# A change to a kernel

A Trainium2 kernel in Tile. Each change is traced through the code before it is run; then its result is given, and at the end why.

## The inputs

From the reference program:

~~~python
D_MODEL = 1024
BATCH = 1
SEQ = 1024
DEPTH = 1
GLA_HEADS = 4
GLA_DK = D_MODEL // 2 // GLA_HEADS
GLA_DV = D_MODEL // GLA_HEADS
GLA_RANK = 16
GLA_GATE_NORM = 16.0
GDN_HEADS = 8
GDN_DK = D_MODEL // GDN_HEADS
GDN_DV = D_MODEL // GDN_HEADS
CONV_K = 4
CHUNK = 64
D_FF = 4 * D_MODEL
EPS = 1e-6
GLA_QK = GLA_HEADS * GLA_DK
GLA_V = GLA_HEADS * GLA_DV
GDN_QK = GDN_HEADS * GDN_DK
GDN_V = GDN_HEADS * GDN_DV
GDN_CONV_DIM = 2 * GDN_QK + GDN_V
IN_WIDTHS = (GLA_QK, GLA_QK, GLA_V, GLA_V, GLA_RANK,
             GDN_CONV_DIM, GDN_V, GDN_HEADS, GDN_HEADS,
             D_MODEL, D_MODEL)
IN_DIM = 2 * GLA_QK + 2 * GLA_V + GLA_RANK + GDN_CONV_DIM + GDN_V + 2 * GDN_HEADS + 2 * D_MODEL
kernel_name = 'hybrid_gla_gdn_gated_merge_block'
_drawn_inputs = setup_inputs
def setup_inputs(seed: int = 0) -> dict:
    key = jax.random.key(seed)
    ks = jax.random.split(key, 24)
    L, D = DEPTH, D_MODEL
    f32 = jnp.float32
    def nrm(k, shape, scale):
        return jax.random.normal(k, shape, f32) * scale
    def gain(k, n):
        return 1.0 + 0.02 * jax.random.normal(k, (L, n), f32)
    dt = jnp.exp(jax.random.uniform(ks[13], (L, GDN_HEADS), f32, np.log(1e-3), np.log(1e-1)))
    return {
        'x': jax.random.normal(ks[0], (BATCH, SEQ, D), f32),
        'c': jax.random.normal(ks[1], (BATCH, D), f32),
        'ada_w': nrm(ks[2], (L, D, 6 * D), D ** -0.5),
        'ada_b': nrm(ks[3], (L, 6 * D), 0.02),
        'pre_mix_w': gain(ks[4], D),
        'post_mix_w': gain(ks[5], D),
        'pre_mlp_w': gain(ks[6], D),
        'post_mlp_w': gain(ks[7], D),
        'w_in': nrm(ks[8], (L, D, IN_DIM), D ** -0.5),
        'gla_w_lr': nrm(ks[9], (L, GLA_RANK, GLA_QK), GLA_RANK ** -0.5),
        'gla_b_lr': nrm(ks[10], (L, GLA_QK), 0.1),
        'gla_onorm_w': gain(ks[11], GLA_DV),
        'gdn_conv_w': nrm(ks[12], (L, CONV_K, GDN_CONV_DIM), CONV_K ** -0.5),
        'gdn_a_log': jnp.log(jax.random.uniform(ks[14], (L, GDN_HEADS), f32, 1.0, 16.0)),
        'gdn_dt_bias': dt + jnp.log(-jnp.expm1(-dt)),
        'gdn_onorm_w': gain(ks[15], GDN_DV),
        'w_branch_gla': nrm(ks[16], (L, GLA_V, D), GLA_V ** -0.5),
        'w_branch_gdn': nrm(ks[17], (L, GDN_V, D), GDN_V ** -0.5),
        'w_out': nrm(ks[18], (L, D, D), D ** -0.5),
        'mlp_w1': nrm(ks[19], (L, D, D_FF), D ** -0.5),
        'mlp_w2': nrm(ks[20], (L, D_FF, D), D_FF ** -0.5),
    }
def setup_inputs(seed=0):
    import zlib
    import numpy as np
    out = dict(_drawn_inputs(seed))
    spreads = {}
    factors = {'pre_mix_w': 3.241,
     'post_mix_w': 4.996,
     'pre_mlp_w': 19.06,
     'post_mlp_w': 24.034,
     'gla_onorm_w': 31.208,
     'gdn_onorm_w': 32.409,
     'gla_b_lr': 3.012}
    for name, (base, spread) in spreads.items():
        noise = np.random.default_rng([zlib.crc32(name.encode()), seed]).standard_normal(out[name].shape)
        drawn = base * np.exp(spread * noise) if base else spread * noise
        out[name] = __import__('jax').numpy.asarray(drawn.astype(out[name].dtype))
    for name, factor in factors.items():
        out[name] = (out[name] * factor).astype(out[name].dtype)
    return out
~~~

## The kernel

This version passes the check below. Parts that the changes do not touch are left out, as marked.

~~~python
from contextlib import ExitStack, nullcontext
import concourse.bass as bass
import concourse.tile as tile
from concourse import mybir
from concourse.masks import make_identity
from concourse._compat import with_exitstack
F32 = mybir.dt.float32
F32R = mybir.dt.float32r
I32 = mybir.dt.int32
U32 = mybir.dt.uint32
AF = mybir.ActivationFunctionType
ALU = mybir.AluOpType
PSUM = bass.MemoryType.PSUM
DRAM = bass.MemoryType.DRAM
D = 1024
S = 1024
NT = 8
EPS = 1e-6
C_AQ, C_AK, C_AV, C_AG, C_LR = 0, 512, 1024, 2048, 3072
C_DQ, C_DK, C_DV, C_DG, C_BETA, C_DA, C_MA, C_MD = 3088, 4112, 5136, 6160, 7184, 7192, 7200, 8224
N4, NWT, NHD, NSL = 30, 8, 4, 2
class InOrder:
    def __init__(self, tc, engine):
        self.tc, self.engine, self.strict, self.last = tc, engine, False, None
    def __getattr__(self, name):
        fn = getattr(self.engine, name)
        if not self.strict:
            return fn
        def call(*args, **kw):
            with self.tc.issue_after(self.last) if self.last else nullcontext():
                r = fn(*args, **kw)
            self.last = r.ins
            return r
        return call
@with_exitstack
def block_kernel(ctx: ExitStack, tc: tile.TileContext, x, c, ada_w, ada_b, pre_mix_w, post_mix_w,
# ... lines 37 to 41 left out
    w_out, mlp_w1, mlp_w2, out = w_out[0], mlp_w1[0], mlp_w2[0], out[0]
    cp = ctx.enter_context(tc.tile_pool(name="cp", bufs=1))
    sm = ctx.enter_context(tc.tile_pool(name="sm", bufs=3))
    w4 = ctx.enter_context(tc.tile_pool(name="w4", bufs=1))
    rp = ctx.enter_context(tc.tile_pool(name="rp", bufs=2))
    pm = ctx.enter_context(tc.tile_pool(name="pm", bufs=2, space=PSUM))
    pa = ctx.enter_context(tc.tile_pool(name="pa", bufs=4, space=PSUM))
    dr = ctx.enter_context(tc.tile_pool(name="dr", bufs=1, space=DRAM))
    V, A, G, T = engines = [InOrder(tc, e) for e in (nc.vector, nc.scalar, nc.gpsimd, nc.tensor)]
    DMA, ST = nc.sync, nc.scalar
    uid, last = [0], {}
    def nm(p):
        uid[0] += 1
        return f"{p}{uid[0]}"
    tag_bufs = {"w4": N4, "wt": NWT, "hd": NHD, "sl": NSL}
    def t4(shape=(128, 1024), dt=F32, p="t", tag="w4"):
        return w4.tile(list(shape), dt, tag=tag, name=nm(p), bufs=tag_bufs[tag])
    def pmt():
        return pm.tile([128, 1024], F32, tag="pm", name=nm("pm"))
    def pat(shape=(128, 512)):
        return pa.tile(list(shape), F32, tag="pa", name=nm("pa"))
    def dump(name, src, dst=None):
        if dbg and name in dbg:
            DMA.dma_start(dbg[name] if dst is None else dst(dbg[name]), src)
    def rsqrt(v, n):
        if n == 64:
            r, t = t4((128, n), p="rs"), t4((128, n), p="rt")
        else:
            r, t = small(n, "rs"), small(n, "rt")
        V.tensor_scalar(t.bitcast(I32), v.bitcast(I32), 1, None, ALU.logical_shift_right)
        V.tensor_scalar(r.bitcast(I32), t.bitcast(I32), -1.0, float(0x5F3759DF), ALU.mult, ALU.add)
        V.tensor_scalar(v, v, -0.5, None, ALU.mult)
        for _ in range(3):
            if n == 1:
                V.scalar_tensor_tensor(t, r, r, v, ALU.mult, ALU.mult)
            else:
                V.tensor_mul(t, r, r)
                V.tensor_mul(t, t, v)
            last["rs"] = V.scalar_tensor_tensor(r, t, 1.5, r, ALU.add, ALU.mult).ins
        return r
    def small(n, p="s", bufs=3, dt=F32):
        return sm.tile([128, n], dt, tag=f"{p}{n}", name=nm(p), bufs=bufs)
# ... lines 84 to 90 left out
        A.activation(t, ps, AF.Tanh, scale=0.5)
        for h_ in (slice(0, 512), slice(512, 1024)):
# ... lines 93 to 95 left out
        A.activation(dst, src, AF.Tanh, scale=0.5)
# ... lines 97 to 105 left out
    for src, n in ((c, 8), (ada_b, 48), (pre_mix_w, 8), (pre_mlp_w, 8), (post_mix_w, 8), (post_mlp_w, 8), (gla_b_lr, 4),
                   (gla_onorm_w, 2), (gdn_onorm_w, 1)):
# ... lines 108 to 116 left out
        for dst, src in smalls[2 * i:2 * i + 2]:
            with tc.issue_after(last["ld"]):
                last["ld"] = DMA.dma_start(dst, src).ins
    ident = cp.tile([128, 128], F32, name="ident")
# ... lines 121 to 126 left out
    raw_lba = rp.tile([128, 8, 32], F32, tag="raw", name=nm("raw"))
# ... lines 128 to 131 left out
    sh2 = cp.tile([128, 8], F32, name="sh2")
    am2 = cp.tile([128, 8], F32, name="am2")
    bm1 = cp.tile([128, 8], F32, name="bm1")
    def load_w(w, c0, n=256):
        raw = rp.tile([128, 8, n], F32, tag="raw", name=nm("raw"))
# ... lines 137 to 139 left out
        e.strict = True
# ... lines 141 to 152 left out
    ps = pat()
# ... lines 154 to 168 left out
        for kp in range(4):
# ... lines 170 to 209 left out
    banks = [pat() for _ in range(4)]
    for _ in range(2):
        ps = pmt()
# ... lines 213 to 220 left out
        banks = [pat() for _ in range(4)]
# ... lines 222 to 260 left out
        def get(k, hf, lo):
            t = L[k] if lo else H[k]
            return t[:, hf * 512:(hf + 1) * 512]
# ... lines 264 to 267 left out
    def at(dt, fn):
        agenda.append((clock[0] + dt, len(agenda) + uid[0] * 100000, fn))
        agenda.sort(key=lambda e: e[:2])
        uid[0] += 1
# ... lines 272 to 276 left out
    def tick():
        clock[0] += 1
        run_due()
    def flush():
        while agenda:
            tick()
    def conv_w_tile(raw_ap, shape, tag="wt", E=G):
        wH = t4(shape, F32R, "wH", tag)
        wL = t4(shape, F32R, "wL", tag)
        A.copy(wH, raw_ap)
        E.tensor_tensor(wL, raw_ap, wH.bitcast(F32), ALU.subtract)
        return wH, wL
    def load_raw(w, c0, n=256):
        return raws0.pop(c0, None) or load_w(w, c0, n)
    def mm3(ps_ap, wh, wl, xh, xl, first, end):
        T.matmul(ps_ap, wh, xh, start=first, stop=False)
        T.matmul(ps_ap, wh, xl, start=False, stop=False)
        last["pe"] = T.matmul(ps_ap, wl, xh, start=False, stop=end).ins
    def dense_k(ps, wH, wL, rhs, k):
        for (wt, lo) in ((wH, 0), (wH, 1), (wL, 0)):
# ... lines 297 to 308 left out
        for w, c0, n, kt, E in plan:
# ... lines 310 to 321 left out
    def dense_b(rhs):
        wH, wL = next_w()
        ps = pmt()
# ... lines 325 to 329 left out
        for _ in range(n):
            yield dense_b(rhs)
    def first_tiles():
# ... lines 333 to 335 left out
        raw = load_raw(w_in, C_DK)
        wH, wL = [t4((128, 8, 128), F32R, "w0", "wt") for _ in range(2)]
        A.copy(wH, raw)
        pl, pk = pmt(), pmt()
        def mm(k, lo, parts="lk"):
            for part in parts:
                for hf in range(2):
                    hs_ = slice(hf * 512, (hf + 1) * 512)
                    st, sp, r_ = k == 0 and lo == 0, k == 7 and lo == 1, h_rhs(k, hf, lo)
# ... lines 345 to 352 left out
        for _ in range(WARM):
# ... lines 354 to 376 left out
        for part in "lk":
# ... lines 378 to 381 left out
        sb = t4((64, 1024), p="lba")
# ... lines 383 to 416 left out
        bt, at = sb64("bt"), sb64("at")
# ... lines 418 to 431 left out
        A.activation(e, e, AF.Exp, scale=-1.0)
# ... lines 433 to 453 left out
        ps = pat()
        for i, src in enumerate((beta, gc, kse)):
# ... lines 456 to 471 left out
        A.activation(y, ps, AF.Copy, scale=ccol[:, 3 * 24 + ct:3 * 24 + ct + 1])
# ... lines 473 to 485 left out
    def blocks(dst, src, rows=range(0, 128, 32)):
# ... lines 487 to 489 left out
    def token_sums(sq, dst, dt, add=0.0):
        z = {}
        def part(hf):
            if not hf:
                z["t"], z["r"] = t4(p="sqt"), small(32, "sqr", 2)
            h_ = slice(hf * 512, (hf + 1) * 512)
            V.transpose(z["t"][:, h_], sq[:, h_])
            V.reduce_sum(z["r"][:, hf * 16:(hf + 1) * 16], r3(z["t"][:, h_], 16), axis=mybir.AxisListType.X)
# ... lines 498 to 506 left out
    def gdn_k(h, ps, dt):
        k = silu_half(conv(ps, 8 + h))
        ktok = t4(p="ktok")
        def tr(hf):
            pt = pat()
            for i in range(4):
                T.transpose(pt[:, i * 128:(i + 1) * 128], k[:, (hf * 4 + i) * 128:(hf * 4 + i + 1) * 128], ident)
            for i in range(4):
                j = hf * 4 + i
                A.activation(ktok[:, j * 128:(j + 1) * 128], pt[:, i * 128:(i + 1) * 128], AF.Square,
                             accum_out=ssK[:, h * 8 + j:h * 8 + j + 1])
            A.copy(ktok[:, hf * 512:(hf + 1) * 512], pt)
            if hf:
                ST.dma_start(kt_d[h], ktok)
# ... lines 521 to 536 left out
    def gdn_A(h, kT, dt):
        dt_ = Dk.pop(h)
        a0 = t4(p="a0")
        def gram(hf):
            pt = pat()
# ... lines 542 to 562 left out
        ps = pat()
# ... lines 564 to 567 left out
    def solve():
# ... lines 569 to 583 left out
        for j in range(1, 63):
            n = 63 - j
            row = X[j // RB][:, j % RB, j + 1:]
            ops, off = [], 0
# ... lines 588 to 607 left out
    def gdn_head(h):
# ... lines 609 to 624 left out
        def u2():
# ... lines 626 to 644 left out
        def att(hf):
            pt = pat()
            for i in range(4):
                sl = slice((hf * 4 + i) * 128, (hf * 4 + i + 1) * 128)
# ... lines 649 to 668 left out
        def wt_(hf):
            pt = pat()
# ... lines 671 to 676 left out
        def vt_(hf):
            pt = pat()
# ... lines 679 to 690 left out
        def c1(t):
            sl = slice(t * 128, (t + 1) * 128)
# ... lines 693 to 696 left out
            v2 = c["vn"] = sm.tile([128, 256], F32, tag="gst", name=nm("vn"), bufs=3)
# ... lines 698 to 700 left out
        def c2(t):
            sl = slice(t * 128, (t + 1) * 128)
# ... lines 703 to 717 left out
            if i == 3:
                for i in range(4):
                    t_ = hf * 4 + i
                    A.activation(ob[:, t_ * 128:(t_ + 1) * 128], po[:, i * 128:(i + 1) * 128], AF.Square,
                                 accum_out=so[:, t_:t_ + 1])
# ... lines 723 to 763 left out
    def gla_head(hh):
# ... lines 765 to 780 left out
        def scores(hf):
            pt = pat()
# ... lines 783 to 792 left out
            a_ = slice(hf * 4, hf * 4 + 4)
# ... lines 794 to 802 left out
        def ktr(hf):
            pt = pat()
# ... lines 805 to 816 left out
        for g in range(2):
            ps = pmt()
            vtile, vlow = t4((128, 4, 256), F32R, p="v"), t4((128, 4, 256), F32R, p="v", tag="hd")
            for i in range(4):
                tok = slice((g * 4 + i) * 128, (g * 4 + i + 1) * 128)
                pp = ps[:, i * 256:(i + 1) * 256]
                for k in range(8):
                    wh, wl = wv[k // 4]
# ... lines 825 to 836 left out
        def state(t):
            st, sl = c["st"], slice(t * 128, (t + 1) * 128)
# ... lines 839 to 847 left out
            V.tensor_tensor(sts[:, t % 2, 1], sn, sts[:, t % 2, 0].bitcast(F32), ALU.subtract)
        def step(t):
            sl = slice(t * 128, (t + 1) * 128)
            vh, vl = [v_[:, t % 4, :] for v_ in vts[t // 4]]
            e = t % 2
            if e == 0:
                c["po"] = pat()
            po = c["po"]
            mm3(po[:, e * 256:(e + 1) * 256], atH[:, t, :], atL[:, t, :], vh, vl, True, t == 0)
            if t:
                sp = sts[:, (t - 1) % 2]
                mm3(po[:, e * 256:(e + 1) * 256], qH[:, sl], qL[:, sl], sp[:, 0], sp[:, 1], False, True)
            if t < NT - 2:
                state(t + 1)
            if e:
                for t_ in (t - 1, t):
                    A.activation(ob[t // 4][:, t_ % 4, :], po[:, (t_ % 2) * 256:(t_ % 2 + 1) * 256], AF.Square,
                                 accum_out=so[:, t_:t_ + 1])
                A.copy(ob[t // 4][:, t % 4 - 1:t % 4 + 1, :], po.rearrange("p (t q) -> p t q", t=2))
            if t == NT - 1:
                V.tensor_scalar(so, so, 1.0 / 256, EPS, ALU.mult, ALU.add)
                r = rsqrt(so, 8)
                for g in range(2):
                    G.tensor_tensor(ob[g], ob[g], colb(r[:, g * 4:g * 4 + 4], 4, 256), ALU.mult)
        at(2, lambda: state(0))
        for t in range(NT):
            at(3 + t, lambda t=t: step(t))
        sg = []
        for psg in dense_n(2, h_rhs):
            sg.append(silu_twice(psg))
            if len(sg) == 1 and hh < 3:
                gla_gate(hh + 1)
        def fin(ft, g, half):
            if not half:
                c["pt"] = t4((128, 512), p="obT")
            pt = c["pt"]
            blocks(r3(pt, 4), ob[g][:, :, ft * 128:(ft + 1) * 128], ((0, 32), (64, 96))[half])
            if not half:
                return
            s_ = sg[ft][:, g * 512:(g + 1) * 512]
            V.scalar_tensor_tensor(s_, pt, gon[:, ft:ft + 1], s_, ALU.mult, ALU.mult)
            if g:
                at(2, lambda: ST.dma_start(oa_d[hh * 2 + ft], sg[ft]))
                dump("oaT", sg[ft], lambda t: t[(hh * 2 + ft) * 128:(hh * 2 + ft + 1) * 128, :])
        for i, dt in enumerate((1, 3, 10, 12, 18, 20, 25, 27) if hh < 3 else (0, 2, 11, 13, 19, 20, 27, 29)):
            at(dt, lambda i=i: fin(i // 4, i // 2 % 2, i % 2))
    sig_d = [[dr.tile([128, 1024], F32, name=f"sg_d{i}_{j}") for j in range(8)] for i in range(2)]
    def branch_gate(i):
        for j, ps in enumerate(dense_n(8, h_rhs)):
            s_ = t4(p="sig")
            sigmoid(s_, ps, A)
            at(4, lambda s_=s_, j=j: ST.dma_start(sig_d[i][j], s_))
            yield
    gw_d = [dr.tile([1024], F32, name=f"gw_d{i}") for i in range(2)]
    ADA = ((2048, 16, 72, None), (3072, 24, None, sh2), (4096, 32, None, am2), (5120, 40, 80, None))
    adat = {}
    def ada_rest(n):
        i, k = divmod(n, 8)
        raw = t4(p="araw", tag="sl")
        DMA.dma_start(raw, ada_w[k * 128:(k + 1) * 128, ADA[i][0]:ADA[i][0] + 1024])
        at(8, lambda: ada_sum(i, k, raw))
    def ada_sum(i, k, raw):
        if k == 0:
            adat[i] = t4(p="aacc", tag="hd")
            V.tensor_scalar(adat[i], raw, sc[:, k:k + 1], None, ALU.mult)
        else:
            V.scalar_tensor_tensor(adat[i], raw, sc[:, k:k + 1], adat[i], ALU.mult, ALU.add)
        if k == 7:
            at(3, lambda: ada_total(i))
    def ada_total(i):
        _, b0, w0, dst = ADA[i]
        acc, ps, bias = adat.pop(i), pat(), adab[:, b0:b0 + 8]
        for j in range(8):
            T.matmul(ps[:, j:j + 1], acc[:, j * 128:(j + 1) * 128], ones[:, 0:1], start=True, stop=True)
        if dst is None:
            g = small(8, "gcol", 1)
            V.tensor_tensor(g, ps[:, 0:8], bias, ALU.add)
            V.tensor_tensor(g, g, vcol[:, w0:w0 + 8], ALU.mult)
            at(2, lambda: ada_row(i, g))
        else:
            V.tensor_tensor(dst, ps[:, 0:8], bias, ALU.add)
            if dst is am2:
                V.scalar_tensor_tensor(am2, am2, 1.0, premlp, ALU.add, ALU.mult)
    def ada_row(i, g):
        ps, row = pat(), sm.tile([128, 256], F32, tag="gst", name=nm("grow"), bufs=3)[:, 0:128]
        T.transpose(ps[0:8, 0:128], g, ident)
        V.tensor_copy(row[0:8], ps[0:8, 0:128])
        ST.dma_start(gw_d[i // 3].rearrange("(r p) -> r p", p=128), row[0:8])
# ... lines 936 to 938 left out
    with tc.issue_after(G.last):
        causal = t4((128, 128), p="causal")
        G.memset(causal, 1.0)
        G.affine_select(out=causal, in_=causal, compare_op=ALU.is_ge, fill=0.0, base=0,
                        pattern=[[1, 128]], channel_multiplier=-1)
        G.tensor_copy(cmask, causal)
        G.memset(negmask, 0.0)
        G.affine_select(out=negmask, in_=negmask, compare_op=ALU.is_ge, fill=-1e30, base=0,
                        pattern=[[1, 128]], channel_multiplier=-1)
    gs = gates_small(sb_lba)
    def key_tiles():
        with tc.issue_after(G.last), tc.issue_after(A.last):
            ahead[1] = next(ahead[0])
        yield pk0
        yield from dense_n(7, h_rhs)
    for h, ps in enumerate(key_tiles()):
# ... lines 955 to 957 left out
        elif h == 1:
# ... lines 959 to 964 left out
    at(26, lambda: next(sv))
    due = 34.0
    for j in range(64):
        at(int(due), lambda: next(sv, None))
        due += (0.3 + j * (63 - j) * 2.2e-3) * 0.9
    smask[0] = t4(p="smask")
    G.memset(smask[0], 1.0)
    G.memset(smask[0].rearrange("p (t q) -> p t q", q=64)[:, :, 0:1], 0.0)
    for i in range(2):
        for j, _ in enumerate(branch_gate(i)):
            if (i, j) == (1, 6):
                gla_gate(0)
    gatt.append(t4((128, 8, 128), p="gatt"))
    G.memset(gatt[0], 0.0)
    for n in range(32):
        at(2 + 13 * n, lambda n=n: ada_rest(n))
    for hh in range(4):
        gla_head(hh)
    class Split:
        def __init__(self, srcs, tags):
            self.srcs, self.tags, self.F, self.H, self.L = srcs, tags, {}, [], []
        def load(self, k):
            f = self.F[k] = t4(p="os", tag=self.tags[k % len(self.tags)])
            DMA.dma_start(f, self.srcs[k])
        def split(self, k):
            f = self.F.pop(k)
            self.H.append(t4(dt=F32R, p="oH"))
            self.L.append(t4(dt=F32R, p="oL"))
            A.copy(self.H[k], f)
            V.tensor_tensor(self.L[k], f, self.H[k].bitcast(F32), ALU.subtract)
        def plan(self, ticks, ahead):
            for k, dt in enumerate(ticks):
                at(max(dt - ahead, 0), lambda k=k: self.load(k))
                at(dt, lambda k=k: self.split(k))
        def rhs(self):
            while len(self.H) < 8:
                tick_free()
            return rhs_full(self.H, self.L)
    def tick_free():
        clock[0] = max(clock[0], agenda[0][0])
        run_due()
    for i in range(2):
        u_ = t4((128, 8, 128), p="U")
        G.memset(u_, 0.0)
        Ub.append(u_)
    oa_s, od_s = Split(oa_d, ("sl", "sl", "hd", "wt")), Split(od_d, ("hd",))
    for h in range(8):
        gdn_head(h)
    def load_sig(i, j):
        s_ = t4(p="sl", tag="sl")
        DMA.dma_start(s_, sig_d[i][j])
        return s_
    za = []
    for j, ps in enumerate(dense_n(8, oa_s.rhs())):
        if j == 5:
            od_s.plan((6, 8, 10, 12, 13, 14, 15, 16), 4)
        s_ = load_sig(0, j)
        z_ = t4(p="za")
        last["ev"] = V.tensor_mul(z_, ps, s_).ins
        za.append(z_)
    mH = [[None] * 2 for _ in range(4)]
    mL = [[None] * 2 for _ in range(4)]
    for j, ps in enumerate(dense_n(8, od_s.rhs())):
        s_ = load_sig(1, j)
        V.tensor_mul(s_, ps, s_)
        V.tensor_add(za[j], za[j], s_)
        dump("mT", za[j], lambda t: t[j * 128:(j + 1) * 128, :])
        for kp, hf in {1: ((0, 0), (0, 1)), 3: ((1, 0), (1, 1)), 5: ((2, 0),), 7: ((3, 0), (2, 1), (3, 1))}.get(j, ()):
            H = mH[kp][hf] = t4((128, 2, 512), F32R, "mH")
            L = mL[kp][hf] = t4((128, 2, 512), F32R, "mL")
            for i in range(2):
                z_ = za[2 * kp + i][:, hf * 512:(hf + 1) * 512]
                V.tensor_copy(H[:, i, :], z_)
                V.tensor_tensor(L[:, i, :], z_, H[:, i, :].bitcast(F32), ALU.subtract)
    wo = []
    for k2 in range(4):
        raw = rp.tile([128, 2, 1024], F32, tag="raw", name=nm("raw"))
        DMA.dma_start(raw, w_out[k2 * 256:(k2 + 1) * 256, :].rearrange("(k p) c -> p k c", p=128))
        for i in range(2):
            wo.append(conv_w_tile(raw[:, i, :], (128, 1024), "wt" if k2 < 2 else "w4", G if k2 < 2 else V))
# ... lines 1045 to 1056 stand in the diff
                for cf in range(2):
# ... lines 1058 to 1209 stand in the diff
_OUTS = [((1, 1024, 1024), 'float32')]
def kernel(**inputs):
    import numpy as _np
    import concourse.bacc as _bacc
    import concourse.tile as _tile
    from concourse import mybir as _mybir
    from concourse.bass_utils import run_bass_kernel_spmd as _run
    nc = _bacc.Bacc("TRN2", target_bir_lowering=False, num_devices=1)
    arrays, args = {}, []
    for name in _INS:
        a = _np.ascontiguousarray(inputs[name])
        arrays[f"in_{name}_dram"] = a
        args.append(nc.dram_tensor(f"in_{name}_dram", a.shape, _mybir.dt.from_np(a.dtype), kind="ExternalInput").ap())
    for i, (shape, dtype) in enumerate(_OUTS):
        dt = _mybir.dt.from_np(_np.dtype(dtype))
        args.append(nc.dram_tensor(f"out_{i}_dram", shape, dt, kind="ExternalOutput").ap())
    with _tile.TileContext(nc) as tc:
        block_kernel(tc, *args)
    r = _run(nc, [arrays], core_ids=[0])
    return r.results[0]["out_0_dram"]
~~~

## The check

Each version is built for the chip and then run in the instruction-level simulator with its race detector on. The run must end, and the outputs must be finite and agree with the reference within bounds. A version can fail by a data race, a semaphore race, a deadlock, NaN or inf, wrong values, a read of memory that it has not written, or a refusal by the build. The simulator fills memory that was never written with NaN and refuses most reads of bytes that still belong to an earlier tile. Tile gives a tile its slot at its first write; tiles of one tag take their slots in the order in which the code first writes them, while other ready work may be reordered; a deadlock over slots is found when the kernel is built. The race detector takes semaphore waits and drains, with what follows from them, as order. Queue order serves between TensorE's matmuls and transposes, except in the row-tile case below; on another engine it does not order a compute instruction's write after an earlier compute instruction's read, whatever the distance. It also counts as data races, when nothing orders them, two engines on one PSUM bank and 32-partition quadrant, reads included; two matmuls from different row tiles of one tiling mode into one bank and quadrant; and two Pool instructions in which different Q7 cores both read or both write the same 16 partitions, the cores being counted from each operand's start partition. A wait on an engine's compute instruction covers its earlier compute instructions. Most reads of SBUF or PSUM bytes last written under another tensor's name are refused, padding included.

## Change 1, to the kernel above

~~~diff
--- before.py
+++ after.py
@@ -1045,12 +1045,113 @@
     gw1 = t4(p="gw1", tag="hd")
     DMA.dma_start(gw1, gw_d[0].partition_broadcast(128))
     x1_d = [dr.tile([128, 1024], F32, name=f"x1_d{i}") for i in range(8)]
-    gH = [[None] * 2 for _ in range(4)]
-    gL = [[None] * 2 for _ in range(4)]
-    h2s = []
+    flush()
+    LD = InOrder(tc, nc.sync)
+    for e in (*engines, LD):
+        e.strict = True
+    sub, add, mul = ALU.subtract, ALU.add, ALU.mult
+    HALF = (slice(0, 512), slice(512, 1024))
+    FULL = slice(0, 1024)
+    def tt(E, o, a, b, op):
+        return E.tensor_tensor(o, a, b, op)
+    def pair_tile(p, tag="w4", dt=F32):
+        return t4((128, 2, 512), dt, p, tag)
+    F = [[None] * 4 for _ in range(2)]
+    ops = {}
+    def split_op(key, src, kps=(0, 1), tag="w4"):
+        for kp in kps:
+            H, L = ops[key, kp] = [pair_tile("o" + key, tag, F32R) for _ in range(2)]
+            A.copy(H, src[kp])
+            tt(V, L, src[kp], H.bitcast(F32), sub)
+    def token_chain(t, ps, xr):
+        hf, to = t // 4, slice(t % 4 * 128, t % 4 * 128 + 128)
+        z, xh = t4(p="z", tag="hd"), t4(p="xh", tag="hd")
+        v, v2 = small(1, "cv"), small(1, "cv")
+        s = {}
+        def norm1():
+            V.tensor_scalar(v, v, 1.0 / D, EPS, ALU.mult, ALU.add)
+            r = rsqrt(v, 1)
+            V.scalar_tensor_tensor(xr, z, r, xr, ALU.mult, ALU.add)
+            dump("x1", xr, lambda y: y[t * 128:(t + 1) * 128, :])
+        def norm2():
+            V.tensor_scalar(v2, v2, 1.0 / D, EPS, ALU.mult, ALU.add)
+            r = rsqrt(v2, 1)
+            V.tensor_scalar(xh, xr, r, None, ALU.mult)
+        def tr(g):
+            pt = pat()
+            for i in range(4):
+                T.transpose(pt[:, i * 128:(i + 1) * 128], xh[:, (g * 4 + i) * 128:(g * 4 + i + 1) * 128], ident)
+            for i in range(4):
+                k = g * 4 + i
+                if F[hf][k // 2] is None:
+                    F[hf][k // 2] = pair_tile("F")
+                A.activation(F[hf][k // 2][:, k % 2, to], pt[:, i * 128:(i + 1) * 128], AF.Identity,
+                             scale=am2[:, k:k + 1], bias=sh2[:, k:k + 1])
+        A.activation(xh, ps, AF.Square, accum_out=v)
+        tt(V, z, ps, gw1, mul)
+        at(1, norm1)
+        at(3, lambda: A.activation(z, xr, AF.Square, accum_out=v2))
+        at(4, norm2)
+        at(6, lambda: LD.dma_start(x1_d[t], xr))
+        at(8, lambda: tr(0))
+        at(9, lambda: tr(1))
+    def load_x(t):
+        xr = t4(p="xr", tag="sl")
+        LD.dma_start(xr, x[t * 128:(t + 1) * 128, :])
+        return xr
+    NG = 16
+    NC_ = 8
+    y_d = [dr.tile([7, 128, 2, 512], F32, name=f"y_d{c}") for c in range(NC_)]
+    u_d = [dr.tile([128, 512], F32, name=f"u_d{g}") for g in range(NG)]
+    def mmc(ps, w, m, start, stop, cont):
+        last["pe"] = T.matmul(ps, w, m, start=start, stop=stop, skip_group_check=cont).ins
+    def prod1(ps, w, key, first):
+        for k in range(4):
+            H, L = ops[key, k // 2]
+            wh, wl, xh, xl = w[:, 0, k], w[:, 1, k], H[:, k % 2], L[:, k % 2]
+            mmc(ps, wh, xh, first and k == 0, False, not first)
+            mmc(ps, wh, xl, False, False, not first)
+            mmc(ps, wl, xh, False, k == 3, not first)
+            if k % 2:
+                tick()
+    def w_high(src):
+        w = t4((128, 2, 4, 128), F32R, "w1", "wt")
+        A.copy(w[:, 0], src)
+        return w
+    def w_low(w, src):
+        tt(V, w[:, 1], src, w[:, 0].bitcast(F32), sub)
+    raw1 = {}
+    def load_pass1(g):
+        r_ = rp.tile([128, 8, 2, 128], F32, tag="raw", name=nm("raw"))
+        for i in range(2):
+            LD.dma_start(r_[:, :, i, :], mlp_w1[:, (g + i) * 256:(g + i) * 256 + 128].rearrange("(k p) c -> p k c", p=128))
+            raw1[g + i] = r_[:, :, i, :]
+    w1 = {}
+    def prep_pass1(g, k, dt):
+        src = raw1[g][:, 4 * k:4 * k + 4, :]
+        def high():
+            w1[g, k] = w_high(src)
+        at(dt, high)
+        at(dt + 1, lambda: w_low(w1[g, k], src))
+    xrs = {0: load_x(0)}
     for t in range(NT):
         hf, to = t // 4, (t % 4) * 128
         ps = pmt()
+        if t + 1 < NT:
+            at(7, lambda t=t: xrs.__setitem__(t + 1, load_x(t + 1)))
+        if t == 4:
+            load_pass1(0)
+        if t == 5:
+            at(6, lambda: split_op("B11", F[0][0:2], (0,)))
+            at(7, lambda: split_op("B11", F[0][0:2], (1,)))
+            load_pass1(2)
+        if t == 6:
+            at(6, lambda: split_op("B21", F[0][2:4], (0,)))
+        if t == 7:
+            prep_pass1(0, 0, 3)
+            prep_pass1(0, 1, 4)
+            at(6, lambda: split_op("B21", F[0][2:4], (1,)))
+            prep_pass1(1, 0, 6)
         for k in range(8):
             H, L = mH[k // 2][hf][:, k % 2, to:to + 128], mL[k // 2][hf][:, k % 2, to:to + 128]
             for (lh, w_) in ((H, 0), (H, 1), (L, 0)):
@@ -1058,152 +1159,344 @@
                     last["pe"] = T.matmul(ps[:, cf * 512:(cf + 1) * 512], lh, wo[k][w_][:, cf * 512:(cf + 1) * 512],
                                           start=(k == 0 and w_ == 0 and lh is H), stop=(k == 7 and lh is L)).ins
             tick()
-        xr = t4(p="xr", tag="sl")
-        DMA.dma_start(xr, x[t * 128:(t + 1) * 128, :])
-        jk = t4(p="jk")
-        v = small(1, "cv")
-        A.activation(jk, ps, AF.Square, accum_out=v)
-        V.tensor_scalar(v, v, 1.0 / D, EPS, ALU.mult, ALU.add)
-        r = rsqrt(v, 1)
-        V.scalar_tensor_tensor(jk, ps, r, gw1, ALU.mult, ALU.mult)
-        V.tensor_add(xr, xr, jk)
-        at(5, lambda xr=xr, t=t: ST.dma_start(x1_d[t], xr))
-        dump("x1", xr, lambda z: z[t * 128:(t + 1) * 128, :])
-        v = small(1, "cv")
-        A.activation(jk, xr, AF.Square, accum_out=v)
-        V.tensor_scalar(v, v, 1.0 / D, EPS, ALU.mult, ALU.add)
-        r = rsqrt(v, 1)
-        V.tensor_scalar(jk, xr, r, None, ALU.mult)
-        h2 = t4((128, 8, 128), p="h2")
-        h2s.append(h2)
-        def tr(g, jk=jk, h2=h2):
-            pt = pat()
-            for i in range(4):
-                T.transpose(pt[:, i * 128:(i + 1) * 128], jk[:, (g * 4 + i) * 128:(g * 4 + i + 1) * 128], ident)
-            for i in range(4):
-                k = g * 4 + i
-                A.activation(h2[:, k, :], pt[:, i * 128:(i + 1) * 128], AF.Identity, scale=am2[:, k:k + 1], bias=sh2[:, k:k + 1])
-        def split(hf=hf):
-            for kp in range(4):
-                H = gH[kp][hf] = t4((128, 2, 512), F32R, "gH")
-                L = gL[kp][hf] = t4((128, 2, 512), F32R, "gL")
-                for i in range(4):
-                    src = h2s[hf * 4 + i][:, 2 * kp:2 * kp + 2, :]
-                    h_, l_ = H[:, :, i * 128:(i + 1) * 128], L[:, :, i * 128:(i + 1) * 128]
-                    V.tensor_copy(h_, src)
-                    V.tensor_tensor(l_, src, h_.bitcast(F32), ALU.subtract)
-        at(9, lambda tr=tr: tr(0))
-        at(10, lambda tr=tr: tr(1))
-        if t % 4 == 3:
-            at(11, split)
-    NG = 16
-    w1t, yt = {}, {}
-    def load_w1(g):
-        raw = load_raw(mlp_w1, g * 256)
-        w1t[g] = [conv_w_tile(raw[:, :, i * 128:(i + 1) * 128], (128, 8, 128)) for i in range(2)]
-    def mlp1(g, hf):
-        ps = pmt()
+        token_chain(t, ps, xrs.pop(t))
+    def t_ops():
+        b11, b21, b12, b22 = [F[hf][2 * kh:2 * kh + 2] for hf in range(2) for kh in range(2)]
+        def cast(key, src, kp, tag="w4"):
+            ops[key, kp] = [pair_tile("o" + key, tag, F32R) for _ in range(2)]
+            A.copy(ops[key, kp][0], src[kp])
+        def low(key, src, kp):
+            H, L = ops[key, kp]
+            tt(V, L, src[kp], H.bitcast(F32), sub)
+        def steps(key, o, a, b, tag="w4"):
+            if a:
+                yield lambda: tt(V, o[0], a[0], b[0], sub)
+                yield lambda: (tt(V, o[1], a[1], b[1], sub), cast(key, o, 0, tag))
+            else:
+                yield lambda: cast(key, o, 0, tag)
+            yield lambda: (low(key, o, 0), cast(key, o, 1, tag))
+            yield lambda: low(key, o, 1)
+        for s_ in (("B22", b22, None, None, "hd"), ("T1", b12, b12, b11), ("T2", b12, b22, b12), ("T3", b11, b12, b11),
+                   ("T4", b21, b21, b12)):
+            yield from steps(*s_)
+    todo = []
+    def some(n):
+        for _ in range(min(n, len(todo))):
+            todo.pop(0)()
+    raw2 = {}
+    def load_pass2(g):
+        r_ = raw2[g] = rp.tile([128, 8, 256], F32, tag="raw", name=nm("raw"))
+        LD.dma_start(r_, mlp_w1[:, g * 256:(g + 1) * 256].rearrange("(k p) c -> p k c", p=128))
+    w2p = {}
+    def prep_pass2(g):
+        raw = raw2[g]
+        q = {(i, k): raw[:, 4 * k:4 * k + 4, i * 128:(i + 1) * 128] for i in range(2) for k in range(2)}
+        def high(key, src):
+            w2p[g, key] = w_high(src)
+        def low(key, src):
+            w_low(w2p[g, key], src)
+        return [lambda: tt(V, q[1, 0], q[1, 0], q[1, 1], add),
+                lambda: (tt(V, q[0, 0], q[1, 0], q[0, 0], sub), high("P5", q[1, 0])),
+                lambda: (high("P6", q[0, 0]), low("P5", q[1, 0])),
+                lambda: (low("P6", q[0, 0]), tt(V, q[1, 0], q[1, 1], q[0, 0], sub)),
+                lambda: (high("P7", q[1, 0]), tt(V, q[0, 1], q[0, 1], q[0, 0], sub), high("P4", q[1, 1])),
+                lambda: (low("P7", q[1, 0]), high("P3", q[0, 1])),
+                lambda: low("P4", q[1, 1]),
+                lambda: low("P3", q[0, 1])]
+    uys = {}
+    def load_uy(g):
+        uy = uys[g] = pair_tile("uy")
+        LD.dma_start(uy[:, 0], u_d[g])
+        LD.dma_start(uy[:, 1], y_d[g // 2][0, :, g % 2, :])
+    at(12, lambda: todo.extend(t_ops()))
+    for g in range(NG):
+        ps = pat()
+        uy = pair_tile("uy", "sl")
+        if g % 2 == 0:
+            at(3, lambda g=g: load_pass1(g + 4) if g + 4 < NG else load_pass2((g + 4 - NG) // 2))
+        if g + 1 < NG:
+            if g:
+                prep_pass1(g + 1, 0, 0)
+            prep_pass1(g + 1, 1, 1)
+        if g == NG - 2:
+            todo += prep_pass2(0)
+        if g == NG - 1:
+            load_uy(0)
+        for j in (1, 3) if g < NG - 2 else range(4):
+            at(j, lambda: some(1))
+        prod1(ps, w1.pop((g, 0)), "B11", True)
+        A.copy(uy[:, 0], ps)
+        prod1(ps, w1.pop((g, 1)), "B21", False)
+        A.activation(uy[:, 1], ps, AF.Relu)
+        A.activation(uy[:, 1], uy[:, 1], AF.Square)
+        def store(g=g, uy=uy):
+            LD.dma_start(u_d[g], uy[:, 0])
+            LD.dma_start(y_d[g // 2][0, :, g % 2, :], uy[:, 1])
+        at(2, store)
+    BANK = {"P6": "b", "P5": "c", "P3": "c", "P7": "d", "P4": "d"}
+    OPS1 = {"P6": "T2", "P7": "T3", "P5": "T1", "P4": "T4", "P3": "B22"}
+    state = {}
+    def banks_of(g):
+        s_ = state[g] = {}
+        p = [pat() for _ in range(3)] if g % 2 else [pmt()]
+        if g % 2:
+            s_["b"], s_["c"], s_["d"] = p
+        else:
+            q_ = pmt()
+            s_["b"], s_["c"], s_["d"] = p[0][:, HALF[0]], p[0][:, HALF[1]], q_[:, HALF[0]]
+        s_["y2"], s_["yx"] = pair_tile("y2"), pair_tile("yx")
+        s_["uy"] = uys.pop(g)
+    def relu2(t):
+        A.activation(t, t, AF.Relu)
+        A.activation(t, t, AF.Square)
+    def done(g, key):
+        s_ = state[g]
+        u2, y11 = s_["uy"][:, 0], s_["uy"][:, 1]
+        y21, y22, y12 = s_["y2"][:, 0], s_["y2"][:, 1], s_["yx"][:, 0]
+        if key == "P6":
+            tt(V, u2, s_["b"], u2, add)
+        elif key == "P7":
+            tt(V, y22, s_["d"], u2, add)
+        elif key == "P5":
+            tt(V, y22, s_["c"], y22, add)
+            relu2(y22)
+        elif key == "P4":
+            tt(V, y21, s_["d"], u2, add)
+            relu2(y21)
+        else:
+            tt(V, y12, s_["c"], u2, add)
+            relu2(y12)
+    def sums_y(g):
+        s_ = state[g]
+        c, e = g // 2, g % 2
+        y11 = s_["uy"][:, 1]
+        y21, y22, y12 = s_["y2"][:, 0], s_["y2"][:, 1], s_["yx"][:, 0]
+        def put(s0, src):
+            LD.dma_start(y_d[c][s0:s0 + src.shape[1], :, e, :].rearrange("s p q -> p s q"), src)
+        if c == NC_ - 1:
+            return [lambda: put(1, s_["y2"]), lambda: put(3, s_["yx"][:, 0:1])]
+        sa, sb = pair_tile("sa"), pair_tile("sb")
+        return [lambda: tt(V, sa[:, 0], y12, y22, add),
+                lambda: (tt(V, sa[:, 1], sa[:, 0], y11, sub), tt(G, sb[:, 0], y11, y12, sub)),
+                lambda: (put(1, s_["y2"]), tt(G, sb[:, 1], y21, sa[:, 1], sub)),
+                lambda: put(3, sa),
+                lambda: None,
+                lambda: put(5, sb)]
+    def product1(g, key):
+        s_ = state[g]
+        prod1(s_[BANK[key]], w2p.pop((g, key)), OPS1[key], key not in ("P3", "P4"))
+        at(0, lambda: done(g, key))
+    GROUPS = ((0,), (1, 2), (3, 4), (5, 6))
+    ORD = ("P1", "P2", "P5", "P3", "P6", "P7", "P4")
+    SLOT = {"P1": 0, "P2": 1, "P4": 2, "P5": 3, "P6": 4, "P7": 5, "P3": 6}
+    seq = [(gi, key, c) for gi, grp in enumerate(GROUPS) for key in ORD for c in grp]
+    yo, wop, wb = {}, {}, {}
+    def load_w2(c, top):
+        if top:
+            r_ = rp.tile([128, 2, 1024], F32, tag="raw", name=nm("raw"))
+            LD.dma_start(r_, mlp_w2[c * 512:(c + 1) * 512, :].rearrange("(g a p) d -> a p g d", g=2, a=2)[0])
+            wb[c, "11"], wb[c, "12"] = r_[:, :, HALF[0]], r_[:, :, HALF[1]]
+        else:
+            for j, h_ in enumerate(HALF):
+                b_ = wb[c, f"2{j + 1}"] = pair_tile("wb")
+                LD.dma_start(b_, mlp_w2[c * 512:(c + 1) * 512, h_].rearrange("(g a p) d -> a p g d", g=2, a=2)[1])
+    def load_y(n):
+        _, key, c = seq[n]
+        H, L = yo[n] = pair_tile("yH", "w4", F32R), pair_tile("yL", "w4", F32R)
+        LD.dma_start(L.bitcast(F32), y_d[c][SLOT[key]])
+    def high_y(n):
+        H, L = yo[n]
+        A.copy(H, L.bitcast(F32))
+    def low_y(n):
+        H, L = yo[n]
+        tt(V, L, L.bitcast(F32), H.bitcast(F32), sub)
+    WSRC = {"P1": "11", "P2": "21", "P5": "12", "P3": "22", "P6": "12", "P7": "11", "P4": "21"}
+    def sum_w(n):
+        _, key, c = seq[n]
+        o, a, b = {"P5": ("12", "12", "11"), "P6": ("12", "22", "12"), "P7": ("11", "12", "11"),
+                   "P4": ("21", "21", "12")}.get(key, (None,) * 3)
+        if o:
+            tt(V, wb[c, o], wb[c, a], wb[c, b], sub)
+    def high_w(n):
+        _, key, c = seq[n]
+        H, L = wop[n] = pair_tile("w2", "wt", F32R), pair_tile("w2", "wt", F32R)
+        A.copy(H, wb[c, WSRC[key]])
+    def low_w(n):
+        _, key, c = seq[n]
+        H, L = wop[n]
+        tt(V, L, wb[c, WSRC[key]], H.bitcast(F32), sub)
+    def stage(n, offs, fn):
+        if n + offs < len(seq):
+            fn(n + offs)
+    def part(ps, y, w, i, first, end, cont):
+        (yH, yL), (wH, wL) = y, w
+        to = slice(i * 128, (i + 1) * 128)
         for f in range(2):
-            wH, wL = w1t[g][f]
-            pp = ps[:, f * 512:(f + 1) * 512]
-            for k in range(8):
-                mm3(pp, wH[:, k, :], wL[:, k, :], gH[k // 2][hf][:, k % 2, :], gL[k // 2][hf][:, k % 2, :], k == 0, k == 7)
-                if k % 2:
-                    tick()
-        r = t4(p="r", tag="hd")
-        A.activation(r, ps, AF.Relu)
-        A.activation(r, r, AF.Square)
-        H, L = t4((128, 2, 512), F32R, "yH"), t4((128, 2, 512), F32R, "yL")
-        r_ = r.rearrange("p (t q) -> p t q", t=2)
-        V.tensor_copy(H, r_)
-        G.tensor_tensor(L, r_, H.bitcast(F32), ALU.subtract)
-        yt[(g, hf)] = (H, L)
-    def load_w2(g):
-        raw = rp.tile([128, 2, 1024], F32, tag="raw", name=nm("raw"))
-        DMA.dma_start(raw, mlp_w2[g * 256:(g + 1) * 256, :].rearrange("(k p) c -> p k c", p=128))
-        return [conv_w_tile(raw[:, i, :], (128, 1024)) for i in range(2)]
-    yacc, post = [None] * NT, []
+            mmc(ps, yH[:, f, to], wH[:, f], first and f == 0, False, cont)
+            mmc(ps, yH[:, f, to], wL[:, f], False, False, cont)
+            mmc(ps, yL[:, f, to], wH[:, f], False, end and f == 1, cont)
+        tick()
+    LOADY = 4
+    def start2():
+        at(0, lambda: (load_w2(0, True), load_y(0)))
+        at(2, lambda: (load_w2(0, False), load_y(1)))
+        at(3, lambda: high_y(0))
+        at(4, lambda: (load_y(2), low_y(0), high_w(0)))
+        at(5, lambda: (low_w(0), high_y(1)))
+        at(6, lambda: (load_y(3), low_y(1), high_w(1)))
+        at(7, lambda: (low_w(1), sum_w(2)))
+    some(len(todo))
+    banks_of(0)
+    ahead2 = prep_pass2(1)
+    for j in range(4):
+        at(j, ahead2.pop(0))
+    product1(0, "P6")
+    for g in range(NG):
+        if g + 1 < NG:
+            load_uy(g + 1)
+            if g + 2 < NG:
+                at(4, lambda g=g: load_pass2(g + 2))
+            for j in range(4):
+                at((2, 3, 4, 5)[j] if g == 0 else j, ahead2.pop(0))
+            if g + 2 < NG:
+                at(5, lambda g=g: ahead2.extend(prep_pass2(g + 2)))
+                for j in range(4):
+                    at((6, 7, 8, 9)[j], lambda: ahead2.pop(0)())
+        else:
+            start2()
+        product1(g, "P7")
+        product1(g, "P5")
+        if g + 1 < NG:
+            banks_of(g + 1)
+            product1(g + 1, "P6")
+        product1(g, "P4")
+        product1(g, "P3")
+        for j, fn in enumerate(sums_y(g)):
+            at(3 + j, fn)
     gw2 = [None]
-    def mlp2(g, w2, toks):
-        for t in toks:
-            hf, to = t // 4, (t % 4) * 128
-            halves = t == NT - 1 and g[-1] == NG - 1
-            ps = [pat(), pat()] if halves else pmt()
-            for cfs in ((0,), (1,)) if halves else ((0, 1),):
-                for g_ in g:
-                    H, L = yt[(g_, hf)]
-                    for f in range(2):
-                        hh_, ll_ = H[:, f, to:to + 128], L[:, f, to:to + 128]
-                        for (lh, w_) in ((hh_, 0), (hh_, 1), (ll_, 0)):
-                            for cf in cfs:
-                                T.matmul(ps[cf] if halves else ps[:, cf * 512:(cf + 1) * 512], lh,
-                                         w2[g_][f][w_][:, cf * 512:(cf + 1) * 512],
-                                         start=(g_ == g[0] and f == 0 and w_ == 0 and lh is hh_),
-                                         stop=(g_ == g[-1] and f == 1 and lh is ll_))
-            if g[0] == 0:
-                yacc[t] = t4(p="ya")
-                V.tensor_copy(yacc[t], ps)
-            elif g[-1] < NG - 1:
-                V.tensor_tensor(yacc[t], ps, yacc[t], ALU.add)
+    big = [pmt(), pmt()]
+    yacc = [t4(p="ya") for _ in range(NT)]
+    pend = {}
+    def read(gi, key, i, ps):
+        a_, h_ = {"P2": (i, 0), "P5": (4 + i, 1), "P3": (i, 1), "P6": (i, 1), "P7": (4 + i, 1), "P4": (4 + i, 0)}[key]
+        dst = yacc[a_][:, HALF[h_]]
+        if gi == 0 and key in ("P2", "P5", "P3", "P4"):
+            A.copy(dst, ps)
+        else:
+            tt(V, dst, ps, dst, add)
+    def read1(i):
+        a_ = big[i // 2][:, HALF[i % 2]].unsqueeze(1).to_broadcast([128, 2, 512])
+        for t in (i, 4 + i):
+            d_ = yacc[t].rearrange("p (a b) -> p a b", a=2)
+            tt(V, d_, a_, d_, add)
+    banks = {}
+    def last_ops():
+        c = NC_ - 1
+        def yb(s0):
+            H, L = yo["e", s0] = pair_tile("yH", "w4", F32R), pair_tile("yL", "w4", F32R)
+            LD.dma_start(L.bitcast(F32), y_d[c][s0])
+        def yh(s0):
+            high_y(("e", s0))
+        def yl(s0):
+            low_y(("e", s0))
+        def wh(key, tag):
+            H, L = wop["e", key] = pair_tile("w2", tag, F32R), pair_tile("w2", tag, F32R)
+            A.copy(H, wb[c, key])
+        def wl(key):
+            H, L = wop["e", key]
+            tt(V, L, wb[c, key], H.bitcast(F32), sub)
+        def gate():
+            gw2[0] = t4(p="gw2", tag="sl")
+            LD.dma_start(gw2[0], gw_d[1].partition_broadcast(128))
+        return [(-3, 0, lambda: (load_w2(c, True), yb(0))), (-3, 2, lambda: (load_w2(c, False), yb(1))),
+                (-2, 0, lambda: (yb(3), yb(2), gate())),
+                (-2, 1, lambda: wh("11", "hd")), (-2, 2, lambda: (wl("11"), yh(0))), (-2, 3, lambda: (yl(0), wh("12", "hd"))),
+                (-1, 0, lambda: (wl("12"), yh(1))), (-1, 1, lambda: (yl(1), wh("21", "wt"))),
+                (-1, 2, lambda: (wl("21"), wh("22", "wt"))), (-1, 3, lambda: (wl("22"), yh(3))),
+                (-1, 4, lambda: (yl(3), yh(2))), (-1, 5, lambda: yl(2))]
+    due = {}
+    for gi, grp in enumerate(GROUPS[1:]):
+        n = seq.index((gi + 1, "P1", grp[0]))
+        for j, c in enumerate(grp):
+            due.setdefault(n - 4 + j, []).append((0, lambda c=c: load_w2(c, True)))
+            due.setdefault(n - 3 + j, []).append((0, lambda c=c: load_w2(c, False)))
+    for n, dt, fn in last_ops():
+        due.setdefault(len(seq) + n, []).append((dt, fn))
+    for n in range(len(seq)):
+        gi, key, c = seq[n]
+        grp = GROUPS[gi]
+        first, end = c == grp[0], c == grp[-1]
+        for dt, fn in due.get(n, ()):
+            at(dt, fn)
+        at(0, lambda n=n: stage(n, LOADY, load_y))
+        at(0, lambda n=n: stage(n, 2, high_y))
+        at(1, lambda n=n: stage(n, 2, low_y))
+        at(1, lambda n=n: stage(n, 2, high_w))
+        at(2, lambda n=n: stage(n, 2, low_w))
+        at(3, lambda n=n: stage(n, 3, sum_w))
+        for i in range(4):
+            if key == "P1":
+                ps = big[i // 2][:, HALF[i % 2]]
+                start, cont = gi == 0 and first, gi > 0
             else:
-                finish(t, ps)
+                if first and key in ("P2", "P5", "P6"):
+                    banks[i] = pat()
+                ps = banks[i]
+                start, cont = first and key in ("P2", "P5", "P6"), key not in ("P2", "P5", "P6")
+            part(ps, yo[n], wop[n], i, start, end, cont)
+            if end and key != "P1":
+                at(1, lambda gi=gi, key=key, i=i, ps=ps: read(gi, key, i, ps))
+            if end and key == "P1" and gi == len(GROUPS) - 1:
+                at(6 + 3 * i, lambda i=i: read1(i))
+        yo.pop(n)
+        wop.pop(n)
+    post = []
     def finish(t, ps):
         ya, xr, jk, yg, end = yacc[t], t4(p="xr"), t4(p="jk"), t4(p="yg"), t == NT - 1
-        DMA.dma_start(xr, x1_d[t])
-        parts = [slice(0, 512), slice(512, 1024)] if end else [slice(0, 1024)]
+        LD.dma_start(xr, x1_d[t])
+        parts = HALF if end else [FULL]
         v2 = small(2, "fv")
         for i, c_ in enumerate(parts):
-            add = V.tensor_tensor(ya[:, c_], ps[i] if end else ps, ya[:, c_], ALU.add).ins
-            sq = A.activation(jk[:, c_], ya[:, c_], AF.Square, accum_out=v2[:, i:i + 1]).ins
+            tt(V, ya[:, c_], ps[i] if end else ps, ya[:, c_], add)
+            A.activation(jk[:, c_], ya[:, c_], AF.Square, accum_out=v2[:, i:i + 1])
         for i, c_ in enumerate(parts):
-            ins = (V if end and not i else G).tensor_tensor(yg[:, c_], ya[:, c_], gw2[0][:, c_], ALU.mult).ins
+            tt(V if end and not i else G, yg[:, c_], ya[:, c_], gw2[0][:, c_], mul)
         while post:
-            post.pop()(add, sq, ins)
+            post.pop()()
         v = small(1, "cv")
         if end:
             V.tensor_add(v, v2[:, 0:1], v2[:, 1:2])
         V.tensor_scalar(v, v if end else v2[:, 0:1], 1.0 / D, EPS, ALU.mult, ALU.add)
         r = rsqrt(v, 1)
-        def scale(add, sq, ins):
+        def scale():
             if t == NT - 2:
-                with tc.issue_after(add):
-                    V.scalar_tensor_tensor(xr, yg, r, xr, ALU.mult, ALU.add)
+                V.scalar_tensor_tensor(xr, yg, r, xr, ALU.mult, ALU.add)
             else:
-                with tc.issue_after(sq):
-                    A.activation(yg, yg, AF.Copy, scale=r)
-                with tc.issue_after(ins):
-                    G.tensor_tensor(xr, xr, yg, ALU.add)
-            DMA.dma_start(out[t * 128:(t + 1) * 128, :], xr)
+                A.activation(yg, yg, AF.Copy, scale=r)
+                tt(G, xr, xr, yg, add)
+            LD.dma_start(out[t * 128:(t + 1) * 128, :], xr)
         if not end:
             post.append(scale)
         else:
             for i, c_ in enumerate(parts):
                 V.scalar_tensor_tensor(xr[:, c_], yg[:, c_], r, xr[:, c_], ALU.mult, ALU.add)
-                (ST if i else DMA).dma_start(out[t * 128:(t + 1) * 128, c_], xr[:, c_])
-    load_w1(0)
-    load_w1(1)
-    mlp1(0, 0)
-    mlp1(1, 0)
-    mlp1(0, 1)
-    mlp1(1, 1)
-    w2 = {0: load_w2(0)}
-    mlp2((0,), w2, range(NT))
-    for g in range(2, NG):
-        load_w1(g)
-        fold = g == NG - 1
-        if not fold:
-            w2[g - 1] = load_w2(g - 1)
-        mlp1(g, 0)
-        if not fold:
-            mlp2((g - 1,), w2, range(0, 4))
-        mlp1(g, 1)
-        if not fold:
-            mlp2((g - 1,), w2, range(4, 8))
-    gw2[0] = t4(p="gw2", tag="hd")
-    DMA.dma_start(gw2[0], gw_d[1].partition_broadcast(128))
-    for g in (NG - 2, NG - 1):
-        w2[g] = load_w2(g)
-    mlp2((NG - 2, NG - 1), w2, range(NT))
+                (ST if i else LD).dma_start(out[t * 128:(t + 1) * 128, c_], xr[:, c_])
+    YS = {(0, 0): 0, (0, 1): 1, (1, 0): 3, (1, 1): 2}
+    flush()
+    for t in range(NT):
+        hf, to = t // 4, slice(t % 4 * 128, t % 4 * 128 + 128)
+        end = t == NT - 1
+        ps = [pat(), pat()] if end else pmt()
+        for cfs in ((0,), (1,)) if end else ((0, 1),):
+            for a_ in range(2):
+                H, L = yo["e", YS[hf, a_]]
+                for f in range(2):
+                    for (lh, w_) in ((H, 0), (H, 1), (L, 0)):
+                        for cf in cfs:
+                            w = wop["e", f"{a_ + 1}{cf + 1}"][w_]
+                            T.matmul(ps[cf] if end else ps[:, HALF[cf]], lh[:, f, to], w[:, f],
+                                     start=(a_ == 0 and f == 0 and w_ == 0 and lh is H), stop=(a_ == 1 and f == 1 and lh is L))
+        finish(t, ps)
 _INS = ['x', 'c', 'ada_w', 'ada_b', 'pre_mix_w', 'post_mix_w', 'pre_mlp_w', 'post_mlp_w', 'w_in', 'gla_w_lr',
         'gla_b_lr', 'gla_onorm_w', 'gdn_conv_w', 'gdn_a_log', 'gdn_dt_bias', 'gdn_onorm_w', 'w_branch_gla',
         'w_branch_gdn', 'w_out', 'mlp_w1', 'mlp_w2']
~~~

### Trace

1. Hunks in order.
 - Hunk 1: `flush()`, then strict order on V, A, G, T and a new `LD` on the sync queue. The norm chain becomes `token_chain` (tags hd, sl, w4, `cv1`). New: `F`, `ops`, `prod1`, pass 1 weight tiles in `wt`, DRAM `y_d` and `u_d`.
 - Hunk 2: the MLP becomes a seven-product scheme. Pass 1 is P1 and P2, pass 2 is P5, P3, P6, P7, P4 for the up matrix. A third phase covers the down matrix for chunks 0..6 with `big`, `banks` and `yacc`. Chunk 7 runs plainly into `finish`.

2. Algebra, up matrix. In `prep_pass2`, q10 becomes A21+A22 (S1), q00 becomes S1-A11 (S2), q10 becomes A22-S2 = A11-A21 (S3), q01 becomes A12-S2 (S4). `high("P5")` and `low("P5")` both come before the step that rewrites q10. `t_ops` gives T1=B12-B11, T2=B22-T1, T3=T2-B11, T4=B21-T2, and each key's `low` is yielded before the next in-place change. `done` gives y22=P7+P1+P6+P5, y21=(P7+P4)+P1+P6, y12=(P5+P3)+P1+P6. All three are right.

3. Algebra, down matrix. The left blocks are y11, y21, y12, y22. Slots 1,2 hold y21,y22; slots 3,4 hold S1,S2; slots 5,6 hold S3 and S4=y21-S2. `SLOT` maps P5:3, P6:4, P7:5, P3:6, P4:2, which fits. `sum_w` yields T1, T2, T3=T2-B11, T4=B21-T2. For group 0, `sum_w(5)` at n=2 reads wb 12 after `sum_w(4)` at n=1 made it T2, and P1's `low_w(0)` is long past. `read` copies first into each half that is new (P2, P5, P3, P4) and adds P6 and P7 to halves already copied, so no `yacc` byte is read unwritten. `read1` adds P1 to all four quarters.

4. Are the PSUM bits right when a group resumes after being read? P3 resumes P5's bank and P4 resumes P7's with `start=False`. By the Trainium skill's PSUM page, the bits stay set until a `first_mm` in that bank and quadrant, and each group has its own 2 KiB bank. `big` is started only at `gi == 0 and first`; both pm slots are held by it, so nothing else clears them. The resumed sums accumulate.

5. PSUM slots in pass 2. Even g takes both pm slots, odd g takes three of four pa slots. P6(g+2) is first written in step g+1 after P7 and P5 of g+1, while `done(g,"P3")` ran on that step's first tick. In phase 3, P5's i=0 takes the bank of P2's i=0, read one tick after its part. Both fit.

6. Tag w4 (30 slots) in the projection loop. At t=6: mH/mL of half 1 8, wo 8, F[0] 4, B11 4, F[1] 4 = 28; `split_op("B21", ..., (0,))` makes 30. Does the next pair, at t=7 tick 6, overflow? By then k=0..5 have run, so three kp of mH/mL (6) and four wo tiles are dead. It closes at 30, provided no older tile is live; `flush()` emptied the agenda before. In pass 1: F 8 + B11/B21 8 = 16; T1 20, T2 24 less b22's 2 = 22, T3 26 less b11's 2, T4 28, then 24.

7. Tag hd (4): gw1, xh(t), then xh(t+1), z(t+1); z(t) dies at tick 3 or 4, and xh(t) lives until `tr(1)` at tick 9. That makes exactly four. B22's four hd tiles start after tick 12, past gw1's last read. Tag sl (2): `load_x(t+1)` at tick 7 follows the store of xr(t-1) at tick 6. uy(1) is first written after the tick where xr(7) and uy(0) are stored (tick 6 after the loop). The slots hold.

8. Tag wt (8). At t=7, `prep_pass1(0, 0, 3)` runs after k=2, when wo[0..2] have freed six slots. In pass 2 at step g>=1, `at(0)` and `at(1)` both fire on the first tick: live P7, P5, P4, P3 of g, and P5, P6, P7, P4, P3 of g+1. That is nine for eight slots. Deadlock? The ninth, A's copy for P3(g+1), waits for P7(g)'s k=2,3 matmuls, which come later in the code. Those need T3, w2p(g,"P7") and bank d, all made earlier; T's order holds only earlier T work. No edge returns from them to A's copy, so this is a stall and no cycle. In phase 3, `wop` holds n..n+2, six tiles.

9. Tag raw (2). Pass 1: `load_pass1(g+4)` at tick 3 follows `w_low` of g+1 at tick 2. Pass 2: raw2[g+2] at tick 4 takes raw2[g], whose prep ended a step earlier, and prep(g+2) is built at tick 5, after the load set its key. Phase 3: c=2's load at n=4 takes c=0's slot after `sum_w(6)` at n=3 tick 3. c=3 at n=17 follows c=1's `sum_w(19)` at n=16. c=7 at n=46 follows c=5's at 44. No reload precedes its slot's last read.

10. Keys before use. w2p(g+1,"P6") high and low run at ticks 8 and 9 of step g-1; for g=0 at latest on tick 1, before P6(1) after tick 4. Pass 1 calls `some` 22 times for 19 `t_ops` steps before g=14. `start2` prepares y 0..3, w 0,1 and `sum_w(2)`, and `stage` continues at +4, +2, +3. `last_ops` finish at dt 5, closed by the `flush()` before the final loop. `YS` maps to slots 0, 1, 3, 2 as stored by `store` and `put` for c=7.

11. Is `L` legal, loaded by DMA as float32 and then multiplied as F32R? As to the values it is right: `low_y` overwrites every element on V as F32R before the matmul, elementwise in place; that does not show whether the build takes the float32 load, which is likely. G runs only SBUF operands (`sb`, `yg`, `xr`). Each V instruction has at most one PSUM tensor. `read1` has a repeated PSUM source only as an input.

12. `token_chain`: xh takes junk squares and is rewritten by `norm2` before `tr`; z is junk only after `norm1` used it. `cv1` has three slots for v, v2 and the next v. x1_d is stored at tick 6, after xr's update at tick 1. `x1_d`, `u_d` and `y_d` are pool tiles, so Tile orders the reloads after the stores.

13. Weighing: no fault was found. The riskiest new access is the ninth `wt` tile in pass 2, closed because P7's remaining matmuls in `prod1` depend only on earlier work. The next is w4 at exactly 30, resting partly on lines left out. The forecast is a pass, with slot deadlock the main remaining doubt.

Verdict before the run: it passes the check (chance of passing: 77 in 100).

### Result

The version passed the check.

## Why change 1 passed

A near version deadlocked:

~~~text
DeadlockException: Deadlock detected!
Tile xr2099_10582 (needed by I-10583, InstDMACopy from kernel.py::31) is waiting for a slot of tag 'sl' of pool 'w4' (bufs=2); all of that tag's slots are held by xr2085_10522, xr2087_10525.
If the tiles on a line above must be live at the same time, raise bufs= for their tag or give some of them another tag.
  line 1519, in kernel: with _tile.TileContext(nc) as tc:
~~~

From that version to this one:

~~~diff
--- before.py
+++ after.py
@@ -1139,5 +1139,5 @@
         ps = pmt()
         if t + 1 < NT:
-            xrs[t + 1] = load_x(t + 1)
+            at(7, lambda t=t: xrs.__setitem__(t + 1, load_x(t + 1)))
         if t == 4:
             load_pass1(0)
~~~

The near version broke at tag `sl`, two slots (`NSL`). In the projection loop it holds one `xr` per token tile. When trip t begins, xr(t-1) still awaits `at(6, lambda: LD.dma_start(x1_d[t], xr))`, registered by `token_chain` at the end of trip t-1, and xr(t) is already loaded.

The near version ran `xrs[t + 1] = load_x(t + 1)` at the top of the trip. `LD` is strict, so each of its DMAs is chained behind the previous one. The third `xr` load waits for a slot; the store that would free one is issued later on `LD` and must follow that load. That is a cycle.

The message shows it: xr2099 waits, xr2085 and xr2087 hold both slots. These are likely rows 2, 0 and 1 in trip t = 1.

Here `at(7, lambda t=t: xrs.__setitem__(...))` is registered at the same clock as the `at(6)` store, so the store is issued one tick earlier and the load then finds a slot coming free. The rule, from the code and the message: a load that needs a slot must not stand ahead, on one ordered queue, of the store that releases it.

On a chip. No chip run of this version is shown, and a pass in the simulator leaves that open.

The trace in hindsight. Step 7 decided it: "`load_x(t+1)` at tick 7 follows the store of xr(t-1) at tick 6" is the line that the near version lacks. It does not state that `LD`'s strict order turns the reverse placement into a cycle. Step 13 ranks the `wt` and w4 counts as riskier, and the near version broke at neither. Recounted: 19 `t_ops` steps against 22 calls once `at(12)` has filled `todo` (28 in all before g = 14), 30 w4 slots, nine `wt` tiles, 49 entries in `seq`. Step 6 rests partly on left-out lines; w4 in pass 2 and the down phase was not summed. The pass settles the slot doubts of steps 6 and 8 for the build.

To carry over. When a change puts loads and stores on one strictly ordered DMA queue, check for each pool tag that the store releasing a slot is issued before the load that needs it. Counting live tiles alone does not show this.
